# A change to a kernel

A Trainium2 kernel in raw Bass. Each change is traced through the code before it is run; then its result is given, and at the end why.

## The inputs

From the reference program:

~~~python
D_MODEL = 2048
BATCH = 1
SEQ = 512
DEPTH = 1
DEC_BATCH = 8
DEC_SEQ = 4
PAST_LEN = 4096
PAGE_SIZE = 128
N_META = 16
H_A = 4
DH_A = 128
D_A = H_A * DH_A
H_IDX = 16
D_IDX = 64
TOPK_MAX = 256
N_BUCKETS = 32
MAX_DIST = 128
Q_BLOCK = 128
H_B = 12
P_B = 64
D_B = H_B * P_B
N_B = 128
G_B = 2
CONV_W = 4
CONV_B = D_B + 2 * G_B * N_B
H_C = 6
DK_C = 128
DV_C = 128
D_C = H_C * DV_C
CONV_C = 2 * H_C * DK_C + H_C * DV_C
D_MIX = D_A + D_B + D_C
D_FF = 4 * D_MODEL
CHUNK = 64
EPS = 1e-6
ATTN_SCALE = DH_A ** -0.5
IDX_SCALE = (H_IDX * D_IDX) ** -0.5
SPLIT_SIZES = (D_A, D_A, D_A, H_IDX * D_IDX, D_IDX, H_IDX, D_B, CONV_B, H_B, CONV_C, D_C, H_C, H_C)
N_IN = sum(SPLIT_SIZES)
kernel_name = "hybrid_dsa_ssd_gdn_decode_step"
~~~

The reference program's inputs, by name, type and shape:

~~~text
x_prompt: float32 [1, 512, 2048]
x_sample: float32 [8, 4, 2048]
cache_k: float32 [1, 320, 128, 4, 128]
cache_v: float32 [1, 320, 128, 4, 128]
cache_kidx: float32 [1, 320, 128, 64]
page_table: int32 [8, 32]
state_ssm_conv: float32 [1, 8, 3, 1280]
state_ssm: float32 [1, 8, 12, 64, 128]
state_gdn_conv: float32 [1, 8, 3, 2304]
state_gdn: float32 [1, 8, 6, 128, 128]
meta_tokens: float32 [16, 2048]
rel_bias: float32 [32, 4]
norm_mix: float32 [1, 2048]
w_in: float32 [1, 2048, 7784]
q_norm: float32 [1, 128]
k_norm: float32 [1, 128]
ssm_conv_w: float32 [1, 4, 1280]
ssm_conv_b: float32 [1, 1280]
ssm_dt_bias: float32 [1, 12]
ssm_A_log: float32 [1, 12]
ssm_D: float32 [1, 12]
ssm_norm: float32 [1, 768]
gdn_conv_w: float32 [1, 4, 2304]
gdn_dt_bias: float32 [1, 6]
gdn_A_log: float32 [1, 6]
gdn_norm: float32 [1, 128]
w_out: float32 [1, 2048, 2048]
norm_mlp: float32 [1, 2048]
w_up: float32 [1, 2048, 8192]
w_down: float32 [1, 8192, 2048]
~~~

## The kernel

This version passes the check below. Parts that the changes do not touch are left out, as marked.

~~~python
from collections import namedtuple
from contextlib import ExitStack
import numpy as np
import concourse.bass as bass
from concourse import mybir
F32 = mybir.dt.float32
U32 = mybir.dt.uint32
I32 = mybir.dt.int32
ALU = mybir.AluOpType
ACT = mybir.ActivationFunctionType
AX = mybir.AxisListType
AP = bass.AP
# ... lines 13 to 455 left out
        before = lambda f: sum(g < f for g in turned_f)
# ... lines 457 to 1464 left out
            act.wait_ge(s["sq_b"], 10)
            act.wait_ge(s["ss_c"], 5)
            act.activation(ss[:, :, 0:2], ss[:, :, 0:2], ACT.Sqrt, bias=sb["eps"][:, 0:1], scale=1.0 / 384
                           ).then_inc(s["root"], 1)
            act.activation(ss[:, :, 2:8], ss[:, :, 2:8], ACT.Sqrt, bias=sb["eps"][:, 0:1], scale=1.0 / DK
                           ).then_inc(s["root"], 1)
            for i in range(5):
                m = NT[i]
                for g in range(3):
                    c = 3 * i + g
                    act.wait_ge(s["turned"], c + 1)
                    act.activation(mix[:, 4 * g:4 * g + 4, P * i:P * i + m], ps[c % 8][:, :, 0:m], ACT.Copy
                                   ).then_inc(s["out"], 1)
        @block.gpsimd
        def _(pool):
            pool.wait_ge(s["c_in"], 16)
            for i in range(5):
                n = NT[i]
                pool.wait_ge(s["silu"], i + 1)
                zc = z[i][0:n, DBm:].rearrange("p (h e) -> p h e", h=HC)
                pool.tensor_tensor(zc, zc, bc(norm_c[0:n, :].unsqueeze(1), [n, HC, DK]), ALU.mult
                                   ).then_inc(s["norm_c_done"], 1)
        @block.vector
        def _(dve):
            step = Chain(dve, s["chain"])
            dve.memset(ss[:, :, :], 1.0).then_inc(s["cleared"], 1)
            def gate(i):
                n = NT[i]
                dve.wait_ge(s["silu"], i + 1)
                dve.tensor_tensor(yb[0:n, i, :], yb[0:n, i, :], z[i][0:n, 0:DBm], ALU.mult).then_inc(s["gated"], 1)
            def sums(i):
                n = NT[i]
                dve.wait_ge(s["sq_c"], i + 1)
                dve.tensor_reduce(ss[0:n, i, 2:8], sq[0:n, :].rearrange("p (h e) -> p h e", h=HC), AX.X, ALU.add
                                  ).then_inc(s["ss_c"], 1)
            dve.wait_ge(s["cleared"], 1)
            for i in range(3):
                gate(i)
            for i in range(2):
                sums(i)
            for i in (3, 4):
                gate(i)
            for i in (2, 3, 4):
                sums(i)
            dve.wait_ge(s["b_in"], 16)
            dve.wait_ge(s["root"], 2)
            step(dve.reciprocal(ss[:, :, :], ss[:, :, :]))
            for i in range(5):
                n = NT[i]
                for k in range(2):
                    part = slice(384 * k, 384 * (k + 1))
                    dve.scalar_tensor_tensor(out=yb[0:n, i, part], in0=yb[0:n, i, part], scalar=ss[0:n, i, k:k + 1],
                                             in1=norm_b[0:n, part], op0=ALU.mult, op1=ALU.mult)
                y3 = yc[0:n, i, :].rearrange("p (h e) -> p h e", h=HC)
                step(dve.tensor_tensor(y3, y3, bc(ss[0:n, i, 2:8].unsqueeze(2), [n, HC, DK]), ALU.mult))
                dve.wait_ge(s["norm_c_done"], i + 1)
                dve.tensor_tensor(yc[0:n, i, :], yc[0:n, i, :], z[i][0:n, DBm:], ALU.mult).then_inc(s["normed"], 1)
        @block.tensor
        def _(pe):
            for i in range(5):
                n = NT[i]
                pe.wait_ge(s["normed"], i + 1)
                for g in range(3):
                    c = 3 * i + g
                    if c >= 8:
                        pe.wait_ge(s["out"], c - 7)
                    for x in range(4):
                        f = 4 * g + x
                        src = (yb if f < 6 else yc)[0:n, i, P * (f % 6):P * (f % 6 + 1)]
                        last = pe.transpose(ps[c % 8][:, x, 0:n], src, sb["ident"][0:n, 0:n])
                    last.then_inc(s["turned"], 1)
KB = 12
UNITS = D // P
TM = TOK - META
UW = KB * P
HM = (TOK - META) // 2
def kept_half(h):
    return slice(h * HM, (h + 1) * HM)
def in_time(*streams):
    due = [next(stream, None) for stream in streams]
# ... lines 1545 to 1556 stand in the diff
    return logits_at(i, h) + (1.5 if i == 0 else 2.8 if i == 4 else 2 * AS_PER[i + 1])
def attend_and_project(nc, dram, consts, sb):
    with ExitStack() as ctx:
        sem = lambda n: ctx.enter_context(nc.semaphore(f"ao_{n}"))
        sbuf = lambda n, s: ctx.enter_context(nc.sbuf_tensor(f"ao_{n}", s, F32))
        psum = lambda n: ctx.enter_context(nc.psum_tensor(f"ao_{n}", [P, CH], F32))
        att, qz = sbuf("att", [P, 9, TOK]), sbuf("qz", [P, 8, 2, TP])
        qT, kT, kiT = att[:, 0:HA, :], att[:, HA:2 * HA, :], att[:, 2 * HA, :]
        v_tok, wi, toe, causal = sbuf("v_tok", [P, 5, DA]), sbuf("wi", [P, 5, HI]), sbuf("toe", [P, HA, 640]), sbuf("causal", [P, P])
        qi4, wq, sel, selw = sbuf("qi4", [P, P]), sbuf("wq", [P, 2]), sbuf("sel", [P, META]), sbuf("selw", [P, 2, META])
        mix = sb["mix"]
        reused, relu = mix[:, :, :].rearrange("p k t -> p (k t)"), sbuf("relu", [P, 2, TP])
        bm, lg = (reused[:, 2 * TP * x:2 * TP * (x + 1)].rearrange("p (x t) -> p x t", x=2) for x in range(2))
        outT = reused[:, 4 * TP:8 * TP].rearrange("p (h t) -> p h t", h=HA)
        xin = reused[:, 8 * TP:8 * TP + 4 * TM].rearrange("p (x t) -> p x t", x=4)
        sc, best = sbuf("sc", [P, 3, TP]), sbuf("best", [P, 2, 8])
        mx, den, pT = sbuf("mx", [P, 2]), sbuf("den", [P, 2]), sbuf("pT", [P, 2, 512])
        mh, tile = sbuf("mh", [P, 2, KB, TM]), sbuf("tile", [P, 2, TM])
        ring, raw, mask = sbuf("ring", [P, 2, 2, UW]), sbuf("raw", [P, PARTS, UW // PARTS]), sbuf("mask", [P, PARTS, UW // PARTS])
        s_ps, t_ps, o_bank = [psum("s0"), psum("s1")], psum("t"), psum("o")
        o_ps = o_bank[:, :].rearrange("p (h d) -> p h d", h=HA)
        w_ps = [psum(f"w{n}") for n in range(4)]
        names = ("par_in", "wi_in", "v_in", "qi_in", "toe_in", "wq_in", "ki_in", "qk_in", "chain", "copied", "w_scaled",
                 "qi4_ready", "blank",
                 "relu_out", "acc", "mask_ready", "bm_ready", "lg_ready", "lg_out", "exp_ready", "p_ready", "p_turned",
                 "pT_out", "pv", "o_out", "score", "sums_out", "mix_saved",
                 "masked", "h_hi", "lo_even", "lo_odd", "product", "added")
        s = {n: sem(n) for n in names}
        x_in, x_out = ([sem(f"{n}{q}") for q in range(4)] for n in ("x_in", "x_out"))
        raw_in, masked_w, hi_ready, split = ([sem(f"{n}{q}") for q in range(PARTS)]
                                             for n in ("raw_in", "masked_w", "hi_ready", "split"))
        bits, f32r = (lambda ap: ap.bitcast(U32)), (lambda ap: ap.bitcast(F32R))
        rows, keys = [P, P, P, P, TAILP], [P * (i + 1) for i in range(4)] + [TP]
        blocks = lambda i: [(P * b, min(P, keys[i] - P * b)) for b in range(i + 1)]
        relus = lambda i, h: HI * (i - 1) + h
        half_of = lambda q: slice(UW // PARTS * q, UW // PARTS * (q + 1))
        WIDE = TP // 2
        wide = ((0, slice(0, WIDE)), (1, slice(WIDE, TP)))
        order = [(when(0, h) - 2.5, "i", 1, h) for h in range(HI)]
        order += [(when(i - 1, h) - 2.5, "i", i, h) for i in (2, 3) for h in range(HI)]
        order += [(when(3, 5), "w", 4, 0), (when(3, 6.5), "w", 4, 1), (when(3, 9), "s", 4, 0)]
        order = sorted(order + [(logits_at(i, h) - 2.5, "h", i, h) for i in range(5) for h in range(HA)])
        spans = {step[1:]: (1 if step[1] == "i" or step[1] == "h" and step[2] < 4 else 2) for step in order}
        first_use, use = {}, 0
        user = []
        for step in order:
            first_use[step[1:]] = use
            user += [step[1:]] * spans[step[1:]]
            use += spans[step[1:]]
        nth = {step[1:]: n for n, step in enumerate(order)}
        def freed(eng, use):
            if use < 2:
                return
            kind, i, h = user[use - 2]
            if kind == "i":
                eng.wait_ge(s["relu_out"], relus(i, h) + 1)
            elif kind == "w":
                eng.wait_ge(s["relu_out"], relus(4, 0) + 2 * h + 2)
            elif kind == "s":
                eng.wait_ge(s["sums_out"], 1)
            else:
                eng.wait_ge(s["lg_out"], HA * i + h + 1)
        bank = lambda step: s_ps[first_use[step] % 2]
        both = lambda step: [(s_ps[(first_use[step] + x) % 2], part) for x, part in wide]
        def lo_done(eng, k):
            if k % 2:
                eng.wait_ge(s["lo_odd"], k // 2 + 1)
            else:
                eng.wait_ge(s["lo_even"], k // 2 + 1)
        def slot_free(eng, n):
            if n >= 2:
                eng.wait_ge(s["product"], 2 * (n - 1))
        block = ctx.enter_context(nc.Block())
        @block.sync
        def _(sp):
            new = dram["projN"]
            flat = lambda name: (dram[name].rearrange("a b t h d -> (a b t) (h d)") if len(dram[name].shape) == 5
                                 else dram[name].rearrange("a b t d -> (a b t) d"))
            w_rows = dram["w_out"][0, DA:, :].rearrange("(q k p) n -> q p k n", q=PARTS, p=P)
            x_t = dram["xT"].rearrange("p (k t) -> p k t", k=KT)
            def weights():
                for n in range(UNITS):
                    yield unit_at(n - 2) + 4 if n > 1 else 0.0
                    for q in range(PARTS):
                        if n:
                            sp.wait_ge(split[q], n)
                        sp.dma_start(raw[:, q, :].rearrange("p (k w) -> p k w", k=KB // PARTS),
                                     w_rows[q][:, :, P * n:P * (n + 1)]).then_inc(raw_in[q], 16)
                    if n == 0:
                        first_inputs()
                    if n == 1:
                        late_inputs()
            def first_inputs():
                att_t = dram["attT"].rearrange("p (x t) -> p x t", x=9)
                sp.dma_start(att[:, 2 * HA, :], att_t[:, 2 * HA, :]).then_inc(s["ki_in"], 16)
                sp.dma_start(causal[:, :], consts["c_causal"]).then_inc(s["par_in"], 16)
                sp.dma_start(sel[:, :], consts["c_sel"]).then_inc(s["par_in"], 16)
                heads = dram["projT"][0:HI * DI, 0:TP].rearrange("(k x p) t -> x p k t", x=2, p=DI)
                for x in range(2):
                    sp.dma_start(qz[DI * x:DI * (x + 1), :, x, :], heads[x]).then_inc(s["qi_in"], 16)
            def late_inputs():
                att_t = dram["attT"].rearrange("p (x t) -> p x t", x=9)
                for i in range(5):
                    tok = slice(P * i, P * i + NT[i])
                    sp.dma_start(wi[0:NT[i], i, :], new[tok, N_WI:N_WI + HI]).then_inc(s["wi_in"], 16)
                sp.dma_start(att[:, 0:2 * HA, :], att_t[:, 0:2 * HA, :]).then_inc(s["qk_in"], 16)
                skew = dram["skew"]
                for h in range(HA):
                    src = AP(tensor=skew.tensor, offset=skew[h].offset + 127, ap=[[767, P], [1, 640]])
                    sp.dma_start(toe[:, h, :], src).then_inc(s["toe_in"], 16)
                for i in range(5):
                    tok = slice(P * i, P * i + NT[i])
                    sp.dma_start(v_tok[0:NT[i], i, :], new[tok, N_V:N_V + DA]).then_inc(s["v_in"], 16)
                for hh in range(8):
                    sp.dma_start(wq[META * hh:META * (hh + 1), :], new[512:TP, N_WI + 2 * hh:N_WI + 2 * hh + 2]
                                 ).then_inc(s["wq_in"], 16)
            def inputs():
                yield 80.0
                for dst, tok, c, n in (("v_prompt", slice(0, TP), N_V, DA), ("v_sample", slice(TP, TOK), N_V, DA),
                                       ("kidx_prompt", slice(0, TP), N_KI, DI), ("kidx_sample", slice(TP, TOK), N_KI, DI)):
                    sp.dma_start(flat(dst), new[tok, c:c + n]).then_inc(s["copied"], 16)
            def x_tiles():
                for n in range(UNITS + 4):
                    if n >= 4:
                        yield unit_at(n - 3) + 5
                        sp.wait_ge(s["added"], 2 * (n - 3))
                        sp.dma_start(x_t[:, n - 4, META:], xin[:, n % 4, :]).then_inc(x_out[n % 4], 16)
                    if n < UNITS:
                        yield 13.0 + n if n < 4 else unit_at(n - 3) + 8
                        if n >= 4:
                            sp.wait_ge(x_out[n % 4], 16 * (n // 4))
                        if n == 0:
                            sp.wait_ge(s["lo_even"], KB // 2)
                            sp.wait_ge(s["lo_odd"], KB // 2)
                        sp.dma_start(xin[:, n % 4, :], x_t[:, n, META:]).then_inc(x_in[n % 4], 16)
            in_time(weights(), inputs(), x_tiles())
            sp.wait_ge(s["o_out"], 5)
            for h in range(HA):
                sp.dma_start(dram["mixT"][:, TOK * h:TOK * h + TP], outT[:, h, :]).then_inc(s["mix_saved"], 16)
            sp.wait_ge(s["mix_saved"], 16 * HA)
            sp.wait_ge(s["copied"], 64)
            for n in range(4):
                sp.wait_ge(x_out[n], 16 * UNITS // 4)
        @block.tensor
        def _(pe):
            def weights():
                for n in range(UNITS):
                    for k in range(KB):
                        yield unit_at(n) + UNIT / KB * k
                        if k % (KB // PARTS) == 0:
                            pe.wait_ge(hi_ready[k // (KB // PARTS)], n + 1)
                            pe.wait_ge(split[k // (KB // PARTS)], n + 1)
                        if n == 0:
                            pe.wait_ge(s["h_hi"], k + 1)
                            lo_done(pe, k)
                        for a, b in ((0, 0), (0, 1), (1, 0)):
                            w = f32r(ring[:, n % 2, a, P * k:P * (k + 1)])
                            for half in range(2):
                                first, last = k == 0 and a == b == 0, k == KB - 1 and a == 1
                                if first and n >= 2:
                                    pe.wait_ge(s["added"], 2 * (n - 2) + half + 1)
                                ins = pe.matmul(w_ps[2 * (n % 2) + half][:, 0:HM], w, f32r(mh[:, b, k, kept_half(half)]),
                                                start=first, stop=last)
                                if last:
                                    ins.then_inc(s["product"], 1)
            def scores():
                for due, kind, i, h in order:
                    yield due
                    step = (kind, i, h)
                    n = rows[i]
                    q = slice(P * i, P * i + n)
                    for x in range(spans[step]):
                        freed(pe, first_use[step] + x)
                    if step == order[0][1:]:
                        pe.wait_ge(s["ki_in"], 16)
                        pe.wait_ge(s["qi_in"], 32)
                    if kind == "h" and i == h == 0:
                        pe.wait_ge(s["qk_in"], 16)
                    half = slice(DI * (h % 2), DI * (h % 2 + 1))
                    if kind == "i":
                        if h == 0:
                            pe.wait_ge(s["blank"], 2 * i)
                        last = pe.matmul(bank(step)[:, 0:keys[i]], qz[:, h // 2, h % 2, q], kiT[:, 0:keys[i]],
                                         start=True, stop=True)
                    elif kind == "w":
                        pe.wait_ge(s["qi4_ready"], 2)
                        for ps, part in both(step):
                            last = pe.matmul(ps[:, 0:WIDE], qi4[half, :], kiT[half, part], start=True, stop=True)
                    elif kind == "s":
                        pe.wait_ge(s["w_scaled"], 2)
                        pe.wait_ge(s["relu_out"], relus(4, 0) + 4)
                        for ps, part in both(step):
                            for p in range(2):
                                last = pe.matmul(ps[0:n, 0:WIDE], selw[:, p, :], relu[:, p, part], start=(p == 0), stop=(p == 1))
                    elif i < 4:
                        last = pe.matmul(bank(step)[:, 0:keys[i]], qT[:, h, q], kT[:, h, 0:keys[i]], start=True, stop=True)
                    else:
                        for ps, part in both(step):
                            last = pe.matmul(ps[0:n, 0:WIDE], qT[:, h, q], kT[:, h, part], start=True, stop=True)
                    last.then_inc(s["score"], 1)
            def turns_of_weights():
                for c in range(5 * HA):
                    i, h = c // HA, c % HA
                    n = rows[i]
                    yield weights_at(i, h) + 1.0
                    pe.wait_ge(s["p_ready"], c + 1)
                    if c:
                        pe.wait_ge(s["pT_out"], c)
                    for b, (k0, kn) in enumerate(blocks(i)):
                        last = pe.transpose(t_ps[0:kn, n * b:n * (b + 1)], lg[0:n, c % 2, k0:k0 + kn],
                                            sb["ident"][0:n, 0:n])
                    last.then_inc(s["p_turned"], 1)
            def values():
                for c in range(5 * HA):
                    i, h = c // HA, c % HA
                    n = rows[i]
                    yield weights_at(i, h) + 3.5
                    pe.wait_ge(s["pT_out"], c + 1)
                    if c == 0:
                        pe.wait_ge(s["v_in"], 16 * 5)
                    if h == 0 and i:
                        pe.wait_ge(s["o_out"], i)
                    for b, (k0, kn) in enumerate(blocks(i)):
                        last = pe.matmul(o_ps[:, h, 0:n], v_tok[0:kn, b, DH * h:DH * (h + 1)],
                                         pT[0:kn, c % 2, n * b:n * (b + 1)], start=(b == 0), stop=(b == i))
                    last.then_inc(s["pv"], 1)
            in_time(scores(), turns_of_weights(), values(), weights())
        @block.scalar
        def _(act):
            def weights():
                for k in range(KB):
                    yield 0.5 + 0.75 * k
                    act.wait_ge(s["masked"], k + 1)
                    act.activation(f32r(mh[:, 0, k, :]), tile[:, k % 2, :], ACT.Copy).then_inc(s["h_hi"], 1)
            def highs():
                for n in range(UNITS):
                    yield unit_at(n - 1) + 1.0 if n else 1.0
                    slot_free(act, n)
                    for q in range(PARTS):
                        act.wait_ge(masked_w[q], n + 1)
                        act.activation(f32r(ring[:, n % 2, 0, half_of(q)]), mask[:, q, :], ACT.Copy).then_inc(hi_ready[q], 1)
            def inputs():
                yield 26.0
                act.wait_ge(s["qi_in"], 32)
                for x in range(2):
                    rows_of_x = slice(DI * x, DI * (x + 1))
                    act.activation(qi4[rows_of_x, :].rearrange("p (k t) -> p k t", k=8), qz[rows_of_x, :, x, 512:TP], ACT.Copy
                                   ).then_inc(s["qi4_ready"], 1)
            def positive():
                for due, kind, i, h in order:
                    step = (kind, i, h)
                    if kind == "i":
                        yield due + 1.2
                        act.wait_ge(s["score"], nth[step] + 1)
                        if relus(i, h) >= 2:
                            act.wait_ge(s["acc"], relus(i, h) - 1)
                        act.activation(relu[:, h % 2, 0:keys[i]], bank(step)[:, 0:keys[i]], ACT.Relu).then_inc(s["relu_out"], 1)
                    if kind == "w":
                        yield due + 1.5
                        act.wait_ge(s["score"], nth[step] + 1)
                        act.wait_ge(s["acc"], relus(4, 0) - 1 + h)
                        for ps, part in both(step):
                            act.activation(relu[:, h, part], ps[:, 0:WIDE], ACT.Relu).then_inc(s["relu_out"], 1)
            def exps():
                for c in range(5 * HA):
                    i, h = c // HA, c % HA
                    n, one = rows[i], lg[0:rows[i], c % 2, 0:keys[i]]
                    yield logits_at(i, h) + 1.2
                    act.wait_ge(s["lg_ready"], c + 1)
                    act.activation(one, one, ACT.Exp, bias=mx[0:n, c % 2:c % 2 + 1], accum_out=den[0:n, c % 2:c % 2 + 1]
                                   ).then_inc(s["exp_ready"], 1)
            def turned_out():
                for c in range(5 * HA):
                    i, h = c // HA, c % HA
                    n = rows[i]
                    yield weights_at(i, h) + 2.0
                    act.wait_ge(s["p_turned"], c + 1)
                    if c >= 2:
                        act.wait_ge(s["pv"], c - 1)
                    last = act.activation(pT[:, c % 2, 0:n * min(i + 1, 4)], t_ps[:, 0:n * min(i + 1, 4)], ACT.Copy)
                    if i == 4:
                        last = act.activation(pT[0:n, c % 2, 4 * n:5 * n], t_ps[0:n, 4 * n:5 * n], ACT.Copy)
                    last.then_inc(s["pT_out"], 1)
            in_time(weights(), highs(), inputs(), positive(), exps(), turned_out())
        @block.gpsimd
        def _(pool):
            def tiles():
                for k in range(0, KB, 2):
                    yield 0.5 + 0.75 * k
                    pool.wait_ge(s["masked"], k + 1)
                    pool.tensor_tensor(f32r(mh[:, 1, k, :]), mix[:, k, META:], tile[:, 0, :], ALU.subtract
                                       ).then_inc(s["lo_even"], 1)
            def lows():
                for n in range(UNITS):
                    yield unit_at(n - 1) + 1.0 if n else 1.0
                    slot_free(pool, n)
                    for q in range(PARTS):
                        pool.wait_ge(masked_w[q], n + 1)
                        pool.tensor_tensor(f32r(ring[:, n % 2, 1, half_of(q)]), raw[:, q, :], mask[:, q, :], ALU.subtract
                                           ).then_inc(split[q], 1)
            def biased():
                for c in range(5 * HA):
                    i, h = c // HA, c % HA
                    n, L = rows[i], keys[i]
                    yield logits_at(i, h) - 3.5
                    pool.wait_ge(s["mask_ready"], i + 1)
                    if c == 0:
                        pool.wait_ge(s["toe_in"], 64)
                        pool.wait_ge(s["lo_even"], KB // 2)
                        pool.wait_ge(s["lo_odd"], KB // 2)
                    if c >= 2:
                        pool.wait_ge(s["lg_out"], c - 1)
                    pool.tensor_tensor(bm[0:n, c % 2, 0:L], toe[0:n, h, 512 - P * i:512 - P * i + L], sc[0:n, i % 3, 0:L],
# ... lines 1870 to 1877 stand in the diff
                    pool.wait_ge(s["blank"], 2 * i)
            in_time(blanks(), tiles(), lows(), biased())
        @block.vector
        def _(dve):
            step = Chain(dve, s["chain"])
            def masks():
                for n in range(UNITS):
                    yield unit_at(n - 1) + 0.5 if n else 0.5
                    for q in range(PARTS):
                        dve.wait_ge(raw_in[q], 16 * (n + 1))
                        if n:
                            dve.wait_ge(hi_ready[q], n)
                            dve.wait_ge(split[q], n)
                        dve.tensor_scalar(bits(mask[:, q, :]), bits(raw[:, q, :]), HIGH, None, ALU.bitwise_and
                                          ).then_inc(masked_w[q], 1)
            def sums():
                for n in range(UNITS):
                    yield unit_at(n + 1) + 3.0
                    dve.wait_ge(x_in[n % 4], 16 * (n // 4 + 1))
                    for half in range(2):
                        dst = xin[:, n % 4, kept_half(half)]
                        dve.wait_ge(s["product"], 2 * n + half + 1)
                        dve.tensor_tensor(dst, dst, w_ps[2 * (n % 2) + half][:, 0:HM], ALU.add).then_inc(s["added"], 1)
            def mix_tile(k):
                if k >= 2:
                    dve.wait_ge(s["h_hi"], k - 1)
                    lo_done(dve, k - 2)
                dve.tensor_scalar(bits(tile[:, k % 2, :]), bits(mix[:, k, META:]), HIGH, None, ALU.bitwise_and
                                  ).then_inc(s["masked"], 1)
                if k % 2:
                    dve.wait_ge(s["masked"], k + 1)
                    dve.tensor_tensor(f32r(mh[:, 1, k, :]), mix[:, k, META:], tile[:, 1, :], ALU.subtract
                                      ).then_inc(s["lo_odd"], 1)
            def inputs():
                for k in range(KB):
                    yield 0.4 + 0.75 * k
                    mix_tile(k)
                dve.wait_ge(s["wi_in"], 16 * 5)
                dve.wait_ge(s["par_in"], 32)
                for i in range(5):
                    step(dve.tensor_scalar(wi[0:NT[i], i, :], wi[0:NT[i], i, :], float(HI * DI) ** -0.5, None, ALU.mult))
                yield when(1, 2)
                dve.wait_ge(s["wq_in"], 16 * 8)
                for p in range(2):
                    dve.tensor_scalar(selw[:, p, :], sel[:, :], wq[:, p:p + 1], float(HI * DI) ** -0.5, ALU.mult, ALU.mult
                                      ).then_inc(s["w_scaled"], 1)
            def add_head(i, h):
                x = sc[:, i % 3, 0:keys[i]]
                dve.wait_ge(s["relu_out"], relus(i, h) + 1)
                if h == 0:
                    if i >= 3:
                        dve.wait_ge(s["bm_ready"], HA * (i - 2))
                    ins = dve.tensor_scalar(x, relu[:, 0, 0:keys[i]], wi[:, i, 0:1], None, ALU.mult)
                else:
                    ins = dve.scalar_tensor_tensor(out=x, in0=relu[:, h % 2, 0:keys[i]], scalar=wi[:, i, h:h + 1],
                                                   in1=x, op0=ALU.mult, op1=ALU.add)
                ins.then_inc(s["acc"], 1)
                dve.wait_ge(s["acc"], relus(i, h) + 1)
                if h == HI - 1:
                    step(dve.tensor_tensor(x[:, P * i:], x[:, P * i:], causal[:, :], ALU.add))
            def logits(i, h):
                c, n, L = HA * i + h, rows[i], keys[i]
                one = lg[0:n, c % 2, 0:L]
                dve.wait_ge(s["bm_ready"], c + 1)
                dve.wait_ge(s["score"], nth["h", i, h] + 1)
                if c >= 2:
                    dve.wait_ge(s["p_turned"], c - 1)
                if i < 4:
                    dve.tensor_tensor(one, bank(("h", i, h))[0:n, 0:L], bm[0:n, c % 2, 0:L], ALU.add).then_inc(s["lg_out"], 1)
                else:
                    (ps0, part0), (ps1, part1) = both(("h", i, h))
                    dve.tensor_tensor(lg[0:n, c % 2, part0], ps0[0:n, 0:WIDE], bm[0:n, c % 2, part0], ALU.add)
                    dve.tensor_tensor(lg[0:n, c % 2, part1], ps1[0:n, 0:WIDE], bm[0:n, c % 2, part1], ALU.add
                                      ).then_inc(s["lg_out"], 1)
                dve.wait_ge(s["lg_out"], c + 1)
                dve.tensor_reduce(mx[0:n, c % 2:c % 2 + 1], one, AX.X, ALU.max, negate=True).then_inc(s["lg_ready"], 1)
            def normalise(i, h):
                c, n = HA * i + h, rows[i]
                one = lg[0:n, c % 2, 0:keys[i]]
                dve.wait_ge(s["exp_ready"], c + 1)
# ... lines 1958 to 2942 left out
def build(nc, dram, consts):
    with ExitStack() as ctx:
# ... lines 2945 to 2984 left out
        with ExitStack() as mixers:
# ... lines 2986 to 2991 left out
            with ExitStack() as inputs:
# ... lines 2993 to 3002 left out
                sb["mix"] = handed.enter_context(nc.sbuf_tensor("mix", [P, KB, TOK], F32, side="right"))
# ... lines 3004 to 3060 left out
~~~

## The check

Each version is built for the chip and then run in the instruction-level simulator with its race detector on. The run must end, and the outputs must be finite and agree with the reference within bounds. A version can fail by a data race, a semaphore race, a deadlock, NaN or inf, wrong values, a read of memory that it has not written, or a refusal by the build. The simulator fills memory that was never written with NaN and refuses most reads of bytes that still belong to an earlier tile.

## Change 1, to the kernel above

~~~diff
--- before.py
+++ after.py
@@ -1545,12 +1545,13 @@
     while any(at is not None for at in due):
         who = min((at, n) for n, at in enumerate(due) if at is not None)[1]
         due[who] = next(streams[who], None)
-AS_FROM, AS_PER = (12.0, 24.0, 50.5, 89.0, 122.5, 156.0), (0.75, 1.65, 2.4, 2.1, 2.1, 3.0)
-FIRST_UNIT, UNIT = 2.0, 10.6
+AS_FROM, AS_PER = (30.0, 42.0, 68.5, 107.0, 140.5, 174.0), (0.75, 1.65, 2.4, 2.1, 2.1, 3.0)
+FIRST_UNIT, UNIT = 2.0, 12.0
+EARLY, EARLY_UNIT = 4, 8.0
 def when(phase, r):
     return AS_FROM[phase] + AS_PER[phase] * r
 def unit_at(n):
-    return FIRST_UNIT + UNIT * n
+    return FIRST_UNIT + EARLY_UNIT * min(n, EARLY) + UNIT * max(0, n - EARLY)
 def logits_at(i, h):
     return when(0, 4 * h + 1.2) if i == 0 else when(i + 1, 4 * h + 1.7) if i < 4 else when(5, 1 + h)
 def weights_at(i, h):
@@ -1870,8 +1871,8 @@
                                        ALU.add).then_inc(s["bm_ready"], 1)
             def blanks():
                 for i in range(1, 4):
-                    yield 0.1 if i == 1 else 8.1 + 0.1 * i
-                    if i == 2:
+                    yield 10.0 + 0.1 * i
+                    if i == 1:
                         pool.wait_ge(s["lo_even"], KB // 2)
                     for x in range(2):
                         pool.memset(qz[DI * (1 - x):DI * (2 - x), :, x, P * i:P * (i + 1)], 0.0).then_inc(s["blank"], 1)
~~~

### Trace

1. The hunks in order.
 - `AS_FROM` has 18.0 added to all six phases, and `AS_PER` is unchanged.
 - `UNIT` goes from 10.6 to 12.0. The new `EARLY, EARLY_UNIT = 4, 8.0` makes `unit_at` 2, 10, 18, 26, 34, then 46 and on. These numbers steer how `in_time` merges the streams on each engine.
 - `blanks` moves to 10.1, 10.2, 10.3, and its `lo_even` wait moves to i == 1. It touches `qz` and the semaphore `blank`.

2. Does the blanks hunk leave a stale or unordered access? The memset writes `qz[DI*(1-x):DI*(2-x), :, x, block i]`. The DMA fills `qz[DI*x:DI*(x+1), :, x, :]`, the other partitions. The two are disjoint. The readers are PE "i" steps, which wait for `blank >= 2*i` at h == 0. Pool issues its last `tiles` entry at 0.5+7.5 = 8.0, before 10.1, so its own `lo_even >= 6` wait can be met. `qi4` reads columns 512:TP, which blanks never writes. This hunk holds.

3. Does the shift reorder `order`? Each due in it comes from `when` or `logits_at`, and all move by 18, so scores keep their relative order. The start is:
 - ("i",1,0) at 30-2.5 = 27.5, use 0
 - ("i",1,1) at 28.25, use 1
 - ("h",0,0) at 30+0.9-2.5 = 28.4, use 2
 - ("i",1,2) at 29.0, use 3

4. First trips of the weight pipeline. PE yields `unit_at(n) + UNIT / KB * k`, so units run 2..13, 10..21, 18..29, 26..37. The step within a unit is 1.0, although early units start 8.0 apart. A stream is sequential, so a due that drops back from 13 to 10 only makes the next entry immediate.
 ACT `highs` for n = 0..4 is due at 1, 3, 11, 19, 27. At n = 2, `slot_free` waits for `product >= 2`. PE's unit 0 needs `h_hi` up to 12, issued by ACT through 8.75, and `hi_ready`/`split` of n = 0. That closes. At n = 3, `product >= 4` needs unit 1, whose last k is due at 21, before any score. PE entries ahead of it need hi and low halves of units 0 and 1, already issued on ACT and Pool. That closes too.
 `sums(0)` at 13 needs `x_in[0]`. Sync issues it at 13 after the `lo_even` and `lo_odd` waits, which are met. PE's unit 2 wait `added >= 1` is therefore reachable.

5. Does the same hold at n = 4, where scores start? ACT's `highs` body at due 27 runs `slot_free(act, 4)`, that is `eng.wait_ge(s["product"], 2 * (n - 1))`, `product >= 6`. Each unit increments `product` twice, at k = 11, a == 1, so 6 needs unit 2 entirely finished. Its k = 11 is due at 18+11 = 29.0.

6. What does PE do before 29.0? The merge gives k = 9 at 27, ("i",1,0) at 27.5, k = 10 at 28, ("i",1,1) at 28.25, then ("h",0,0) at 28.4. The last calls `freed(pe, 2)`: `user[0]` is ("i",1,0), so it waits for `relu_out >= relus(1,0)+1 = 1`. PE stops here with `product` at 4.

7. Who raises `relu_out` first? Only ACT's `positive`, whose first entry is due at 27.5+1.2 = 28.7. It stands after the `highs` entry at 27 in ACT's program, and ACT sits there at `product >= 6`. Could another ACT stream supply it? `inputs` at 26 increments `qi4_ready`, and `exps` starts at 30.9+1.2 = 32.1. Neither does. No other engine increments `relu_out`. The circle is closed: ACT needs PE's unit 2, PE needs ACT's first Relu, and each wait precedes the wanted instruction on its own in-order stream.

8. Is this circle absent with the old constants? There, unit n ended at `unit_at(n)` + 10.6·11/12 = +9.72, while `highs(n+2)` stood at +11.6, so every product was queued before its wait. Now the early figures are +11 and +9. Pool's `lows(4)` at 27 waits on the same `product >= 6`, a further victim.

9. No race or bad address appears in the altered lines, since the data waits remain. The unseen DVE stream timings cannot break the circle, because neither `product` nor `relu_out` comes from DVE. The forecast is a hang on every schedule, at ACT's `product >= 6` and PE's `relu_out >= 1`.

Verdict before the run: it deadlocks (chance of passing: 3 in 100).

### Result

The version deadlocked.

~~~text
DeadlockException: Deadlock detected!
simulate(): machine quiescent with 9 timeline(s) still parked — deadlock:
  Core 0: ACT waits for PE, PE waits for ACT.
  The program has branches, so an instruction said to be still to come may never run.
  Core 0: ACT is stuck at I-17100 (EventSemaphore, just before kernel.py:1798): ao_product (Sem188) is 4 and must be >= 6. PE I-15696 (Matmult, kernel.py:1719) would add 1, but comes 7 instructions after I-15688, where PE is stuck; 27 more instructions would add to it.
  Core 0: PE is stuck at I-15688 (EventSemaphore, just before kernel.py:1753): ao_relu_out (Sem130) is 0 and must be >= 1. ACT I-17105 (Activation, kernel.py:1814) would add 1, but comes 3 instructions after I-17100, where ACT is stuck; 51 more instructions would add to it.
  Core 0: SP is stuck at I-15326 (DMACopy, kernel.py:1644): ao_split0 (Sem179) is 4 and must be >= 5. PL I-17455 (TensorTensor, kernel.py:1856) would add 1, but comes 1 instruction after I-17454, where PL is stuck; 11 more instructions would add to it.
  Core 0: DVE is stuck at I-17680 (TensorTensor, kernel.py:1901): ao_product (Sem188) is 4 and must be >= 5. PE I-15696 (Matmult, kernel.py:1719) would add 1, but comes 7 instructions after I-15688, where PE is stuck; 27 more instructions would add to it.
  Core 0: PL is stuck at I-17454 (EventSemaphore, just
~~~

## Trying a fix

Steps 4 to 7 found it: ACT's `ao_product` 4 of 6 and PE's `ao_relu_out` 0 of 1 close the circle. `UNIT / KB * k` spreads early units over 11.0 despite their 8.0 spacing; the stride must follow each unit's own spacing.

~~~diff
--- before.py
+++ after.py
@@ -1704,5 +1704,5 @@
                 for n in range(UNITS):
                     for k in range(KB):
-                        yield unit_at(n) + UNIT / KB * k
+                        yield unit_at(n) + (unit_at(n + 1) - unit_at(n)) / KB * k
                         if k % (KB // PARTS) == 0:
                             pe.wait_ge(hi_ready[k // (KB // PARTS)], n + 1)
~~~

Unit 2 now ends at 25.33, before the first score at 27.5 and ACT's `highs` at 27. Unit 3 ends at 33.33, before `highs` at 35; late units keep a margin of 2.0, above the old 1.88. The early margin of 1.67 is smaller, and PE can stall on a logits entry, likely due near 33.9. That and the left-out DVE entries are the remaining risk; no wait, address or space total changes. Chance of passing: 83 in 100.

The patched version passed the check.

The run confirms that a stride taken from each unit's own spacing removes the hang; the patched version was not run on a chip. It cures the fault: no wait was added, and the change's constants stay whole. The try's 33.9 and its remark on DVE guess at left-out lines. The blanks hunk was never tested alone. Later due times for `highs` and `lows` might also serve, giving up some of the lead of the weight splits; that was not run.

## Why change 1 failed

`in_time` turns the due times into a fixed instruction order on each engine. The rule is that a unit's last product must come on PE before any entry that waits, directly or through another engine, for an instruction standing behind the matching ring-slot wait on ACT or Pool.

The same waits stood in the kernel before the change. Only the margin between a unit's end and the slot wait kept them apart.

The cycle lies in the program's own semaphore waits, so by the code a chip would hang too; not run.

The trace in hindsight. The forecast of a hang was right, and steps 5 to 7 decided it. Step 9 held that the unseen DVE timings cannot break the circle, and the message agrees: DVE is stuck waiting for `ao_product`, which PE raises, so it is a victim. Step 8 named Pool as a further victim; the message has PL parked, and SP's line shows it one instruction short of the `split` increment that SP needs. The pass of the patched version bears out the comparison in step 8 of a unit's spread with its slot wait.

To carry over. When a change alters time constants that only order each engine's stream, recompute the due time of the last increment in a unit against every wait on it, and look for a second wait running back between the same two engines, directly or through others. Check above all that the spread inside a unit still fits the new spacing between units.
